# A change to a kernel

A Trainium2 kernel in Tile for eight cores. Each change is traced through the code before it is run; then its result is given, and at the end why.

## The inputs

From the reference program:

~~~python
D_MODEL = 1024
BATCH = 1
SEQ = 512
DEPTH = 1
HEAD_DIM = 64
H_FOX = 8
H_DSA = 8
W_FOX = H_FOX * HEAD_DIM
W_DSA = H_DSA * HEAD_DIM
MIX_WIDTH = W_FOX + W_DSA
H_IDX = 8
D_IDX = 64
TOPK_MAX = 256
Q_BLOCK = 128
EPS = 1e-6
IN_WIDTHS = (
    W_FOX, W_FOX, W_FOX,
    H_FOX,
    W_FOX,
    W_DSA, W_DSA, W_DSA,
    H_IDX * D_IDX,
    D_IDX,
    H_IDX,
    W_DSA,
)
N_IN = sum(IN_WIDTHS)
IN_SPLITS = tuple(int(v) for v in np.cumsum(IN_WIDTHS)[:-1])
kernel_name = "hybrid_fox_dsa_adaln_block"
_drawn_inputs = setup_float32
def setup_float32(seed: int = 0) -> dict:
    key = jax.random.key(0)
    ks = jax.random.split(key, 10)
    f32 = jnp.float32
    x = jax.random.normal(ks[0], (BATCH, SEQ, D_MODEL), f32)
    c = jax.random.normal(ks[1], (BATCH, D_MODEL), f32)
    w_mod = jax.random.normal(ks[2], (DEPTH, D_MODEL, 3 * D_MODEL), f32) * (0.5 * D_MODEL ** -0.5)
    b_mod = jax.random.normal(ks[3], (DEPTH, 3 * D_MODEL), f32) * 0.02
    norm_gain = 1.0 + 0.05 * jax.random.normal(ks[4], (DEPTH, D_MODEL), f32)
    w_in = jax.random.normal(ks[5], (DEPTH, D_MODEL, N_IN), f32) * (D_MODEL ** -0.5)
    b_forget = jax.random.normal(ks[6], (DEPTH, H_FOX), f32) * 0.1
    w_out = jax.random.normal(ks[7], (DEPTH, MIX_WIDTH, D_MODEL), f32) * (MIX_WIDTH ** -0.5)
    final_gain = 1.0 + 0.05 * jax.random.normal(ks[8], (D_MODEL,), f32)
    return {"x": x, "c": c, "w_mod": w_mod, "b_mod": b_mod, "norm_gain": norm_gain,
            "w_in": w_in, "b_forget": b_forget, "w_out": w_out, "final_gain": final_gain}
def setup_float32(seed=0):
    import zlib
    import numpy as np
    out = dict(_drawn_inputs(seed))
    spreads = {}
    factors = {'b_mod': 3.366, 'norm_gain': 2.771, 'b_forget': 8.0}
    for name, (base, spread) in spreads.items():
        noise = np.random.default_rng([zlib.crc32(name.encode()), seed]).standard_normal(out[name].shape)
        drawn = base * np.exp(spread * noise) if base else spread * noise
        out[name] = __import__('jax').numpy.asarray(drawn.astype(out[name].dtype))
    for name, factor in factors.items():
        out[name] = (out[name] * factor).astype(out[name].dtype)
    return out
def setup_inputs():
    return {k: jnp.asarray(v).astype(jnp.bfloat16) for k, v in setup_float32(0).items()}
~~~

## The kernel

This version passes the check below.

~~~python
from contextlib import ExitStack
import numpy as np
import ml_dtypes
import concourse.bass as bass
from concourse import mybir
from concourse.libnrt import PhysicalAddress, get_dma_mask_from_physical, logical_to_physical_core_id
from concourse.masks import make_identity
bf = mybir.dt.bfloat16
f32 = mybir.dt.float32
AF = mybir.ActivationFunctionType
OP = mybir.AluOpType
AX = mybir.AxisListType
EIGHT = ("core_a", "core_b", "hbm")
GROUPS = [list(range(8))]
NEG = -1.0e30
FLOOR = -1.0e29
def input_shard_spec():
    return {
        "x": (None, EIGHT, None),
        "w_mod": (None, None, EIGHT),
        "w_out": (None, EIGHT, None),
    }
O_QA, O_KA, O_VA, O_F, O_GA = 0, 512, 1024, 1536, 1544
O_QB, O_KB, O_VB, O_QI, O_KI, O_WI, O_GB = 2056, 2568, 3080, 3592, 4104, 4168, 4176
def _tables():
    p = np.arange(128)
    sel = np.zeros((128, 2, 4, 8, 16), np.float32)
    for lane in p:
        r = lane % 64
        sel[lane, lane // 64, r // 16, :, r % 16] = 1.0
    r = p % 64
    s = 256 * (p // 64)[:, None] + np.arange(256)[None, :]
    mk = np.zeros((128, 8, 256), np.float32)
    for c in range(8):
        t = 128 * (r // 16) + 16 * c + (r % 16)
        mk[:, c] = np.where(s > t[:, None], NEG, 0.0) + -1e-20 * s
    slope = 2.0 ** (-(np.arange(8) + 1.0))
    al = np.zeros((2, 1040 + 4096), np.float32)
    for h in range(8):
        for b in range(4):
            c = 16 + (h * 4 + b) * 32
            al[:, c : c + 16] = 2.0 ** (-(h + 1.0))
    k = np.arange(512)
    al[0, 1040:] = np.tile(256 * (k // 256), 8)
    al[1, 1040:] = np.tile(k % 256, 8)
    return (
        sel.reshape(128, 1024).astype(ml_dtypes.bfloat16),
        mk.reshape(128, 2048),
        al.astype(ml_dtypes.bfloat16),
    )
WARM0, WARM1, WARM2, WARM3, WARM4, WARM5, WARM6 = 5, 2, 4, 3, 0, 2, 6
def kernel(tc, ins, outs):
    nc = tc.nc
    sel_np, mk_np, al_np = _tables()
    d_sel = nc.inline_tensor(sel_np, "t_sel")
    d_mk = nc.inline_tensor(mk_np, "t_mk")
    d_al = nc.inline_tensor(al_np, "t_al")
    out = outs[0][0]
    with tc.tile_pool(name="sb", bufs=1) as sb, tc.tile_pool(
        name="ps", bufs=1, space=bass.MemoryType.PSUM
    ) as ps, tc.manual_schedule(), ExitStack() as stack:
        def psum(name, tag="mm", bufs=2, dtype=f32):
            return ps.tile([128, 512], dtype, tag=tag, bufs=bufs, name=name)
        def crit(name):
            return psum(name, "c", 1)
        def big(name):
            return psum(name, "big", 4)
        def sbt(shape, dtype, name, **kw):
            return sb.tile(list(shape), dtype, name=name, **kw)
        NSEM = 15
        used = iter(range(NSEM))
        def send(dst, src, pat, kind, stream, **kw):
            recv = cc.sems[next(used)]
            inc = cc.remote_dma_broadcast_einops(dst, src, remote_sem=recv, **{kind: pat}, **kw)
            cc.wait_inc(recv, inc, acquire=[dst])
        def exchange(dst, src, stream):
            send(dst, src.rearrange("d (s r) -> d s r", s=8), "H d S r -> S d H r", "rearrange", stream)
        def by_owner(ap):
            return ap.rearrange("d (s b i) -> d b s i", s=8, b=4)
        def nat(ap):
            return ap.rearrange("d (b s i) -> d b s i", s=8, b=4)
        xT = [sbt([128, 8, 256], bf, "xT%d" % h) for h in range(2)]
        xN = sbt([128, 8, 512], bf, "xN")
        modA = sbt([128, 8, 3], f32, "modA")
        ivA = sbt([128, 8, 4], bf, "ivA")
        RfA = sbt([128, 8, 64], f32, "RfA")
        qio = sbt([128, 8, 64], f32, "qio")
        woA = sbt([128, 8, 1024], bf, "woA")
        vbA = sbt([128, 8, 256], bf, "vbA")
        kbA = sbt([66, 8, 512], bf, "kbA")
        qbo = sbt([64, 8, 64], bf, "qbo")
        sgbo = sbt([128, 8, 64], bf, "sgbo")
        yao = sbt([128, 8, 64], bf, "yao")
        oN = sbt([128, 2, 2, 4, 256], bf, "oN")
        shared = [t[:] for t in (*xT, xN, modA, ivA, RfA, qio, woA, vbA, kbA, qbo, sgbo, yao, oN)]
        cc = stack.enter_context(tc.collective(replica_groups=GROUPS, shared_outs=shared, sems=NSEM))
        wi = ins["w_in"][0].rearrange("(k p) n -> p k n", p=128)
        Wq = sbt([128, 8, 136], bf, "Wq")
        Wa = sbt([128, 8, 128], bf, "Wa")
        Wv = sbt([128, 8, 129], bf, "Wv")
        Wb = sbt([128, 8, 256], bf, "Wb")
        xo = sbt([128, 512], bf, "xo")
        stc = sbt([8, 128], bf, "stc")
        st = sbt([32, 128], bf, "st")
        wm = sbt([128, 8, 384], bf, "wm")
        wms = ins["w_mod"][0].rearrange("(k p) n -> p k n", p=128)
        nc.sync.dma_start(out=wm[:, 0:4, :], in_=wms[:, 0:4, :])
        nc.scalar.dma_start(out=stc[:], in_=ins["c"][0].rearrange("(k p) -> k p", p=128))
        nc.sync.dma_start(out=xo[:], in_=ins["x"][0].rearrange("t (f c) -> (t f) c", f=2))
        nc.sync.dma_start(out=wm[:, 4:8, :], in_=wms[:, 4:8, :])
        nc.scalar.dma_start(out=st[0:8, :], in_=ins["norm_gain"][0].rearrange("(k p) -> k p", p=128))
        nc.scalar.dma_start(out=st[8:32, :], in_=ins["b_mod"][0].rearrange("(k p) -> k p", p=128))
        pid = nc.sync.partition_id()
        def load_w(dst, off, n=64):
            nc.sync.dma_start(out=dst, in_=wi[:, :, bass.ds(pid * n + off, n)])
        nc.sync.dma_start(out=Wq[:, :, 64:128], in_=wi[:, :, O_KI : O_KI + 64])
        load_w(Wq[:, :, 0:64], O_QI)
        zz = sbt([128, 512], bf, "zz")
        nc.vector.memset(zz[:], 0.0)
        dum = sbt([1, 4], f32, "dum")
        nc.scalar.activation(dum[:, 0:1], zz[0:1, 0:1], AF.Tanh)
        ident = sbt([128, 128], bf, "ident")
        make_identity(nc, ident[:])
        pidp = nc.gpsimd.partition_id()
        eps = sbt([128, 1], f32, "eps")
        nc.gpsimd.memset(eps[:], 1e-6)
        expo = sbt([128, 2], f32, "expo")
        nc.gpsimd.memset(expo[:, 0:1], -0.5)
        nc.gpsimd.memset(expo[:, 1:2], 0.5)
        i2f = sbt([128, 64], f32, "i2f")
        nc.vector.tensor_tensor(i2f[:], ident[:, 0:64], ident[:, 64:128], OP.add)
        i4 = sbt([128, 32], f32, "i4")
        nc.vector.tensor_reduce(i4[:], ident[:].rearrange("k (c m) -> k m c", c=4), AX.X, OP.add)
        pair = sbt([128, 4, 32], f32, "pair")
        nc.vector.tensor_copy(pair[:], i4[:].unsqueeze(1).broadcast_to([128, 4, 32]))
        c1 = sbt([4, 1], f32, "c1")
        nc.vector.tensor_copy(c1[:], ident[0:4, 2:3])
        c0 = sbt([4, 1], f32, "c0")
        nc.vector.tensor_scalar(c0[:], c1[:], -1.0, 1.0, OP.mult, OP.add)
        tm0 = sbt([128, 512], bf, "tm0")
        nc.gpsimd.memset(tm0[:], 1.0)
        nc.gpsimd.affine_select(
            tm0[:, 0:128], tm0[:, 0:128], pattern=[[1, 128]], compare_op=OP.is_ge, fill=0.0, base=0, channel_multiplier=-1
        )
        causal = sbt([128, 128], bf, "causal")
        nc.gpsimd.memset(causal[:], 0.0)
        nc.gpsimd.affine_select(
            causal[:], causal[:], pattern=[[-1, 128]], compare_op=OP.is_ge, fill=NEG, base=0, channel_multiplier=1
        )
        i2d = sbt([128, 128], f32, "i2d")
        tok = sbt([128, 2, 64], f32, "tok")
        nc.vector.tensor_copy(tok[:, 0, :], ident[:, 0::2])
        nc.vector.tensor_tensor(tok[:, 1, :], ident[:, 0::2], ident[:, 1::2], OP.add)
        nc.vector.tensor_copy(i2d[:].rearrange("k (t a) -> k t a", a=2), tok[:, 1, :].unsqueeze(2).broadcast_to([128, 64, 2]))
        swap = sbt([128, 2, 64], f32, "swap")
        nc.vector.tensor_copy(swap[:, 0, :], ident[:, 64:128])
        nc.vector.tensor_copy(swap[:, 1, :], ident[:, 0:64])
        qz = sbt([66, 16 + 1024], bf, "qz")
        po = [ps.tile([128, 512], f32, tag="o", bufs=1, name="po0")]
        def warm(n, t):
            for _ in range(n):
                nc.tensor.matmul(t[:], zz[:, 0:128], zz[:], start=True, stop=True)
        warm(WARM6, po[0])
        ptc = psum("ptc", dtype=bf)
        nc.tensor.transpose(ptc[:, 0:8], stc[:], ident[0:8, 0:8])
        cT = sbt([128, 8], f32, "cT")
        nc.vector.tensor_copy(cT[:], ptc[:, 0:8])
        th = sbt([128, 8], f32, "th")
        nc.scalar.activation(th[:], cT[:], AF.Tanh, scale=0.5)
        caf = sbt([128, 8], f32, "caf")
        nc.vector.scalar_tensor_tensor(caf[:], th[:], 1.0, cT[:], OP.add, OP.mult)
        ca = sbt([128, 8, 2], bf, "ca")
        nc.vector.tensor_copy(ca[:, :, 0], caf[:])
        nc.vector.tensor_tensor(ca[:, :, 1], caf[:], ca[:, :, 0], OP.subtract)
        pm = psum("pmod")
        def mod_part(k0):
            for k in range(k0, k0 + 4):
                for j in range(3):
                    nc.tensor.matmul(
                        pm[:, 2 * j : 2 * j + 2], wm[:, k, 128 * j : 128 * j + 128], ca[:, k, :],
                        start=k == 0 and j == 0, stop=k == 7 and j == 2,
                    )
        ptr = psum("ptr", dtype=bf)
        for j in range(4):
            nc.tensor.transpose(ptr[:, 128 * j : 128 * j + 128], xo[:, 128 * j : 128 * j + 128], ident[:])
        xto = sbt([128, 8, 64], bf, "xto")
        ptrv = ptr[:].rearrange("p (j t h) -> p h j t", j=4, h=2)
        sq = sbt([128, 512], bf, "sq")
        ssq = sbt([128, 1], f32, "ssq")
        nc.scalar.activation(sq[:], xo[:], AF.Square, accum_out=ssq[:])
        nc.vector.tensor_copy(xto[:, 0:4, :], ptrv[:, 0])
        nc.scalar.copy(xto[:, 4:8, :], ptrv[:, 1])
        warm(1, po[0])
        mod_part(0)
        mod_part(4)
        pss = crit("pss")
        nc.tensor.matmul(pss[:, 0:1], i2d[:], ssq[:], start=True, stop=True)
        mod = sbt([128, 3], f32, "mod")
        nc.vector.tensor_reduce(mod[:], pm[:, 0:6].rearrange("p (j l) -> p j l", l=2), AX.X, OP.add)
        send(modA[:], mod[:], "R p f -> S p R f", "repeat", "m")
        for h in range(2):
            send(xT[h][:], xto[:, 4 * h : 4 * h + 4, :].rearrange("p k t -> p (k t)"), "R p f -> S p R f", "repeat", "x")
        ms = sbt([128, 1], f32, "ms")
        nc.vector.tensor_scalar(ms[:], pss[:, 0:1], 1.0 / 1024, 1e-6, OP.mult, OP.add)
        warm(WARM1, po[0])
        pst = ps.tile([128, 512], bf, tag="big", bufs=4, name="pst")
        nc.tensor.transpose(pst[:, 0:32], st[:], ident[0:32, 0:32])
        stT = sbt([128, 32], f32, "stT")
        nc.vector.tensor_copy(stT[:], pst[:, 0:32])
        opb = sbt([128, 8], f32, "opb")
        nc.vector.tensor_scalar(opb[:], stT[:, 16:24], 1.0, None, OP.add)
        st2 = sbt([128, 2], f32, "st2")
        nc.gpsimd.tensor_tensor(st2[:], ms[:].broadcast_to([128, 2]), expo[:], OP.pow)
        warm(WARM0, po[0])
        Rf = RfA[:].rearrange("p r t -> p (r t)")
        mk = sbt([128, 256], f32, "mk")
        selt = sbt([128, 1024], bf, "selt")
        wo = sbt([128, 1024], bf, "wo")
        fg = sbt([128, 256], bf, "fg")
        bfg = sbt([128, 1], bf, "bfg")
        modc = sbt([128, 24], f32, "modc")
        nc.vector.tensor_scalar(modc[:].rearrange("p (r j) -> p r j", j=3), modA[:], 0.5, None, OP.mult)
        am = sbt([128, 8], f32, "am")
        nc.vector.tensor_tensor(am[:], modc[:, 8:16], opb[:], OP.add)
        nc.vector.tensor_tensor(am[:], am[:], stT[:, 0:8], OP.mult)
        sh = sbt([128, 8], f32, "sh")
        nc.vector.tensor_tensor(sh[:], modc[:, 0:8], stT[:, 8:16], OP.add)
        shl = sbt([128, 8, 4], bf, "shl")
        nc.vector.tensor_copy(shl[:, :, 0:3], sh[:].unsqueeze(2).broadcast_to([128, 8, 3]))
        xn = sbt([128, 512], bf, "xn")
        nc.vector.tensor_scalar(xn[:], xo[:], st2[:, 0:1], None, OP.mult)
        nc.vector.tensor_tensor(shl[:, :, 3], sh[:], shl[:, :, 0], OP.subtract)
        pso = big("pso")
        nc.tensor.matmul(pso[:, 0:64], st2[:, 0:1].broadcast_to([128, 128]), tok[:, 0, :], start=True, stop=True)
        pbi = psum("pbi")
        for kk in range(8):
            nc.tensor.matmul(pbi[0:4, 0:128], shl[:, kk, :], Wq[:, kk, 0:128], start=kk == 0, stop=kk == 7)
        WH = sbt([128, 8, 136], bf, "WH")
        WL = sbt([128, 8, 136], bf, "WL")
        inv4 = sbt([4, 512], bf, "inv4")
        b4 = sbt([4, 136], bf, "b4")
        xR = sbt([128, 8, 512], bf, "xR")
        xTo = sbt([128, 8, 2, 64], bf, "xTo")
        p1 = crit("p1")
        def xk(k):
            return xT[k // 4][:, :, 64 * (k % 4) : 64 * (k % 4) + 64]
        def heads(ap):
            return ap.rearrange("p (r t) -> p r t", r=8)
        def modulate(k, eng):
            src, dst = xN[:, :, 64 * k : 64 * k + 64], heads(xR[:, k, :])
            if eng is nc.scalar:
                eng.activation(dst, src, AF.Identity, scale=am[:, k : k + 1], bias=sh[:, k : k + 1])
            else:
                eng.tensor_scalar(dst, src, am[:, k : k + 1], sh[:, k : k + 1], OP.mult, OP.add)
        bh = sbt([4, 136], bf, "bh")
        bd = sbt([4, 136], f32, "bd")
        bh0 = sbt([4, 136], f32, "bh0")
        def fold(t, c, d):
            nc.vector.tensor_copy(bh[:, c:d], t[0:4, c:d])
            nc.vector.tensor_scalar(bh0[:, c:d], bh[:, c:d], c0[:], None, OP.mult)
            nc.vector.tensor_tensor(bd[:, c:d], t[0:4, c:d], bh[:, c:d], OP.subtract)
            nc.vector.scalar_tensor_tensor(b4[:, c:d], bd[:, c:d], c1[:], bh0[:, c:d], OP.mult, OP.add)
        for k in range(8):
            nc.scalar.activation(WH[:, k, 0:128], Wq[:, k, 0:128], AF.Copy, scale=am[:, k : k + 1])
            nc.vector.scalar_tensor_tensor(
                WL[:, k, 0:128], Wq[:, k, 0:128], am[:, k : k + 1], WH[:, k, 0:128], OP.mult, OP.subtract
            )
            if k == 1:
                sto = sbt([128, 64], f32, "sto")
                nc.vector.tensor_copy(sto[:], pso[:, 0:64])
                ivo = sbt([128, 4], bf, "ivo")
                nc.vector.tensor_copy(ivo[:], st2[:, 1:2].broadcast_to([128, 4]))
                gb16 = sbt([128, 8], bf, "gb16")
                nc.vector.tensor_tensor(ivo[:, 1:2], st2[:, 1:2], ivo[:, 0:1], OP.subtract)
                nc.vector.tensor_tensor(gb16[:], modc[:, 16:24], stT[:, 24:32], OP.add)
                nc.vector.tensor_copy(Wq[0:1, 0, 128:129], sto[0:1, 0:1])
                nc.sync.dma_start(out=Wq[:, :, 128:136], in_=wi[:, :, O_WI : O_WI + 8])
                send(RfA[:], sto[:], "R p t -> S p R t", "repeat", "st")
                send(ivA[:], ivo[:], "R p f -> S p R f", "repeat", "iv")
            if k == 2:
                xnto = sbt([128, 8, 64], bf, "xnto")
                ptnv = ptn[:].rearrange("p (j t h) -> p h j t", j=4, h=2)
                nc.vector.tensor_copy(xnto[:, 0:4, :], ptnv[:, 0])
            if k == 6:
                nc.scalar.copy(xnto[:, 4:8, :], ptnv[:, 1])
                nc.gpsimd.tensor_copy(xTo[:, :, 1, :], xTo[:, :, 0, :])
                send(xN[:], xnto[:].rearrange("p k t -> p (k t)"), "R p f -> S p R f", "repeat", "xn")
            nc.tensor.matmul(p1[:], WH[:, k, 0:128], xk(k), start=k == 0, stop=False)
            nc.tensor.matmul(p1[:], WL[:, k, 0:128], xk(k), start=False, stop=False)
            if k == 0:
                ptn = psum("ptn", dtype=bf)
                for j in range(4):
                    nc.tensor.transpose(ptn[:, 128 * j : 128 * j + 128], xn[:, 128 * j : 128 * j + 128], ident[:])
                for h in range(2):
                    xTf = xT[h][:].rearrange("p r f -> p (r f)").rearrange("p (b e k q i) -> p e q b k i", b=4, e=2, k=4, q=4)
                    nc.gpsimd.tensor_copy(
                        xTo[:, 4 * h : 4 * h + 4, 0, :].rearrange("p k (b i) -> p b k i", i=16),
                        xTf[:, bass.ds(pidp // 4, 1), bass.ds(pidp % 4, 1)].rearrange("p e q b k i -> p (e q b) k i"),
                    )
            if k == 5:
                pinv = psum("pinv")
                for r in range(8):
                    nc.tensor.matmul(
                        pinv[0:4, 64 * r : 64 * r + 64], ivA[:, r, :], ident[:, 0::2], start=True, stop=True
                    )
        nc.scalar.copy(inv4[:], pinv[0:4, :])
        fold(pbi, 0, 128)
        nc.tensor.matmul(p1[:], b4[:, 0:128], inv4[:], start=False, stop=True)
        pbw = psum("pbw")
        for kk in range(8):
            nc.tensor.matmul(pbw[0:4, 128:136], shl[:, kk, :], Wq[:, kk, 128:136], start=kk == 0, stop=kk == 7)
        aw = sbt([128, 8, 8], f32, "aw")
        nc.vector.tensor_tensor(aw[:], Wq[:, :, 128:136], am[:].unsqueeze(2).broadcast_to([128, 8, 8]), OP.mult)
        nc.vector.tensor_copy(WH[:, :, 128:136], aw[:])
        nc.vector.tensor_tensor(WL[:, :, 128:136], aw[:], WH[:, :, 128:136], OP.subtract)
        invo = sbt([4, 2, 64], bf, "invo")
        for a in range(2):
            nc.gpsimd.tensor_copy(
                invo[:, a].rearrange("o (b i) -> o b i", i=16),
                inv4[:].rearrange("o (b s i) -> o s b i", s=8, i=16)[:, bass.ds(pidp, 1)].rearrange("o s b i -> o (s b) i"),
            )
        qi = sbt([64, 512], f32, "qi")
        nc.scalar.copy(by_owner(qi[:]), nat(p1[0:64, :]))
        exchange(qio[64:128], qi[:], "qi")
        nc.scalar.copy(mk[0:1, 0:1], qi[0:1, 0:1])
        ki = sbt([128, 512], f32, "ki")
        nc.vector.tensor_tensor(ki[64:128, :], p1[64:128, :], Rf[64:128, :], OP.mult)
        fold(pbw, 128, 136)
        nc.scalar.copy(ki[0:64, :], ki[64:128, :])
        gr = []
        for h in range(2):
            pg = crit("pg") if h else big("pg")
            for j in range(4):
                nc.tensor.matmul(
                    pg[:, 128 * j : 128 * j + 128], gb16[:, 4 * h + j : 4 * h + j + 1].broadcast_to([128, 128]), ident[:],
                    start=True, stop=True,
                )
            gr.append(sbt([128, 512], bf, "gr", bufs=2))
            nc.scalar.copy(gr[h][:], pg[:])
        pw = psum("pw")
        for k in range(8):
            lhs = xTo[:, k].rearrange("p a t -> p (a t)")
            nc.tensor.matmul(pw[:, 0:8], lhs, WH[:, k, 128:136], start=k == 0, stop=False)
            nc.tensor.matmul(pw[:, 0:8], lhs, WL[:, k, 128:136], start=False, stop=False)
        nc.tensor.matmul(pw[:, 0:8], invo[:].rearrange("o a t -> o (a t)"), b4[:, 128:136], start=False, stop=True)
        nc.vector.tensor_copy(qio[0:64, 0:4, :], qio[64:128, 0:4, :])
        wown = sbt([128, 4], f32, "wown")
        for e in range(2):
            nc.vector.tensor_copy(wown[64 * e : 64 * e + 64], pw[64 * e : 64 * e + 64, e:8:2])
        modulate(0, nc.gpsimd)
        modulate(2, nc.scalar)
        modulate(3, nc.vector)
        Wd = sbt([128, 4, 64], f32, "Wd")
        for p_ in (2, 0, 3, 1):
            nc.gpsimd.tensor_scalar(Wd[:, p_, :], i2f[:], wown[:, p_ : p_ + 1], None, OP.mult)
        nc.sync.dma_start(out=mk[:], in_=d_mk[:, bass.ds(pid * 256, 256)])
        load_w(Wv[:, :, 0:64], O_VA)
        load_w(Wv[:, :, 64:128], O_VB)
        load_w(Wv[:, :, 128:129], O_F, n=1)
        nc.sync.dma_start(out=bfg[:], in_=ins["b_forget"][:, bass.ds(pid, 1)].broadcast_to([128, 1]))
        load_w(Wa[:, :, 0:64], O_QA)
        load_w(Wa[:, :, 64:128], O_KA)
        nc.sync.dma_start(out=wo[:], in_=ins["w_out"][0])
        for i, o in enumerate([O_QB, O_KB, O_GA, O_GB]):
            load_w(Wb[:, :, 64 * i : 64 * i + 64], o)
        nc.sync.dma_start(out=selt[:], in_=d_sel[:, :])
        nc.sync.dma_start(out=qz[64:66, :], in_=d_al[:, 0:1040])
        nc.sync.dma_start(out=kbA[64:66].rearrange("e h t -> e (h t)"), in_=d_al[:, 1040:5136])
        for q in range(4):
            nc.sync.dma_start(
                out=fg[32 * q : 32 * q + 32, :],
                in_=ins["final_gain"][None, 256 * q : 256 * q + 256].broadcast_to([32, 256]),
            )
        modulate(1, nc.gpsimd)
        rel = sbt([128, 4, 512], f32, "rel")
        tiles = {}
        order = (2, 0, 3, 1)
        for p_ in order:
            t = tiles[p_] = big("sc")
            u = slice(64 * (p_ // 2), 64 * (p_ // 2) + 64)
            nc.tensor.matmul(
                t[:], qio[u, 2 * p_ : 2 * p_ + 2, :].rearrange("d h r -> d (h r)"), ki[u, :], start=True, stop=True
            )
        psc = crit("psc")
        for i, p_ in enumerate(order):
            if i % 2:
                nc.scalar.activation(rel[:, p_, :], tiles[p_][:], AF.Relu)
            else:
                nc.vector.tensor_scalar(rel[:, p_, :], tiles[p_][:], 0.0, None, OP.max)
            if i == 0:
                modulate(4, nc.vector)
                modulate(5, nc.vector)
            if i == 2:
                modulate(6, nc.vector)
                modulate(7, nc.vector)
            for f in range(2):
                nc.tensor.matmul(
                    psc[64 * f : 64 * f + 64, 0:256], Wd[:, p_, :], rel[:, p_, 256 * f : 256 * f + 256],
                    start=i == 0, stop=i == 3,
                )
        nc.vector.memset(qz[0:64], 0.0)
        woS = sbt([128, 1024], bf, "woS")
        for h in range(2):
            nc.gpsimd.tensor_tensor(woS[:, 512 * h : 512 * h + 512], gr[h][:], wo[:, 512 * h : 512 * h + 512], OP.mult)
        mb0 = sbt([128, 128], bf, "mb0")
        nc.vector.tensor_scalar(mb0[:], mk[:, 0:128], FLOOR, NEG, OP.is_lt, OP.mult)
        sc = sbt([128, 256], f32, "sc")
        nc.vector.tensor_tensor(sc[:], psc[:, 0:256], mk[:], OP.add)
        vals = sbt([128, 128], f32, "vals")
        wk = sbt([128, 256], f32, "wk")
        state = dict(cur=sc, i=0)
        def rounds(n, fill=()):
            fill = list(fill)
            for _ in range(n):
                i = state["i"]
                nc.vector.max(vals[:, 8 * i : 8 * i + 8], state["cur"][:])
                if fill:
                    fill.pop(0)()
                if i < 15:
                    nc.vector.match_replace(wk[:], vals[:, 8 * i : 8 * i + 8], state["cur"][:], 2 * NEG)
                    state["cur"] = wk
                    if fill:
                        fill.pop(0)()
                state["i"] = i + 1
            assert not fill
        def proj(w, name):
            t = psum(name)
            for k in range(8):
                nc.tensor.matmul(t[:], w[:, k, :], xR[:, k, :], start=k == 0, stop=k == 7)
            return t
        va = sbt([128, 4, 64], bf, "va")
        vb = sbt([128, 4, 64], bf, "vb")
        pv = [psum("pv") for _ in range(2)]
        for t4 in range(4):
            o = 129 * (t4 % 2)
            for k in range(8):
                nc.tensor.matmul(
                    pv[t4 // 2][:, o : o + 129], xR[:, k, 128 * t4 : 128 * t4 + 128], Wv[:, k, :],
                    start=k == 0, stop=k == 7,
                )
        z = sbt([128, 4], f32, "z")
        for h in range(2):
            pvh = pv[h][:, 0:258].rearrange("p (a d) -> p a d", a=2)
            nc.scalar.activation(
                z[:, 2 * h : 2 * h + 2], pvh[:, :, 128], AF.Identity, bias=bfg[:]
            )
            nc.scalar.copy(va[:, 2 * h : 2 * h + 2], pvh[:, :, 0:64])
            nc.scalar.copy(vb[:, 2 * h : 2 * h + 2], pvh[:, :, 64:128])
        az = sbt([128, 4], f32, "az")
        nc.scalar.activation(az[:], z[:], AF.Abs)
        nc.scalar.activation(az[:], az[:], AF.Exp, scale=-1.0)
        nc.scalar.activation(az[:], az[:], AF.Ln, bias=1.0)
        rz = sbt([128, 4], f32, "rz")
        nc.scalar.activation(rz[:], z[:], AF.Relu, scale=-1.0)
        nlf = sbt([128, 4], f32, "nlf")
        nc.gpsimd.tensor_tensor(nlf[:], az[:], rz[:], OP.add)
        nlb = sbt([128, 2, 4], bf, "nlb")
        nc.gpsimd.tensor_copy(nlb[:, 0, :], nlf[:])
        nc.gpsimd.tensor_tensor(nlb[:, 1, :], nlf[:], nlb[:, 0, :], OP.subtract)
        nc.scalar.activation(dum[:, 1:2], zz[0:1, 0:1], AF.Exp)
        send(vbA[:], vb[:].rearrange("p a d -> p (a d)"), "R p f -> S p R f", "repeat", "vb")
        p2 = proj(Wa, "p2")
        qa = sbt([64, 512], bf, "qa")
        ka = sbt([64, 512], bf, "ka")
        nc.scalar.copy(ka[:], p2[64:128, :])
        nc.scalar.mul(qa[:], p2[0:64, :], 0.125)
        p3 = proj(Wb[:, :, 0:128], "p3")
        qb = sbt([64, 512], bf, "qb")
        nc.scalar.mul(by_owner(qb[:]), nat(p3[0:64, :]), 0.125)
        exchange(qbo[:], qb[:], "qb")
        kb = sbt([128, 512], bf, "kb")
        nc.scalar.copy(kb[64:128], p3[64:128, :])
        send(kbA[0:64], kb[64:128], "R p f -> S p R f", "repeat", "kb")
        send(woA[:], woS[:], "R p f -> S p R f", "repeat", "wo")
        pcu = crit("pcu")
        for i in range(4):
            n = 512 - 128 * i
            for e in range(2):
                nc.tensor.matmul(
                    pcu[:, 128 * i : 512], nlb[:, e, i : i + 1].broadcast_to([128, 128]), tm0[:, 0:n],
                    start=i == 0 and e == 0, stop=i == 3 and e == 1,
                )
        bcu = sbt([128, 512], f32, "bcu")
        nc.scalar.copy(bcu[:], pcu[:])
        fs = []
        for b in range(4):
            n = 128 * (b + 1)
            t = big("fs")
            nc.tensor.matmul(t[:, 0:n], qa[:, 128 * b : 128 * b + 128], ka[:, 0:n], start=True, stop=False)
            nc.tensor.matmul(t[:, n - 128 : n], ident[:], causal[:], start=False, stop=True)
            fs.append(t)
        ptA = sbt([128, 4, 512], bf, "ptA")
        fx = {}
        def fox1(b):
            n = 128 * (b + 1)
            lg = sbt([128, 512], f32, "lg", bufs=4)
            nm = sbt([128, 1], f32, "nm", bufs=4)
            nc.vector.tensor_tensor_reduce(lg[:, 0:n], fs[b][:, 0:n], bcu[:, 0:n], 1.0, NEG, OP.add, OP.max, nm[:])
            nmn = sbt([128, 1], f32, "nmn", bufs=4)
            nc.scalar.mul(nmn[:], nm[:], -1.0)
            pb = sbt([128, 512], bf, "pb", bufs=4)
            rs = sbt([128, 1], f32, "rs", bufs=4)
            nc.scalar.activation(pb[:, 0:n], lg[:, 0:n], AF.Exp, bias=nmn[:], accum_out=rs[:])
            fx[b] = pb, rs
        def fox2(b):
            pb, rs = fx[b]
            rc = sbt([128, 1], f32, "rc", bufs=4)
            nc.vector.reciprocal(rc[:], rs[:])
            dg = sbt([128, 128], bf, "dg", bufs=4)
            if b < 2:
                nc.gpsimd.tensor_scalar(dg[:], ident[:], rc[:], None, OP.mult)
            else:
                nc.scalar.activation(dg[:], ident[:], AF.Copy, scale=rc[:])
            fx[b] = pb, dg
        def fox3(b):
            n = 128 * (b + 1)
            pb, dg = fx[b]
            pt = crit("pt") if b % 2 else psum("pt")
            for j in range(b + 1):
                nc.tensor.matmul(
                    pt[:, 128 * j : 128 * j + 128], pb[:, 128 * j : 128 * j + 128], dg[:], start=True, stop=True
                )
            nc.scalar.copy(ptA[:, 0 : b + 1, 128 * b : 128 * b + 128], pt[:, 0:n].rearrange("p (j q) -> p j q", q=128))
        nc.gpsimd.tensor_copy(
            qz[0:64, 16:1040].rearrange("d (hb i) -> d hb i", i=32)[:, :, 0:16],
            qbo[:].rearrange("d h (b i) -> d (h b) i", i=16),
        )
        rounds(8)
        rounds(1, [lambda: fox1(0), lambda: fox1(1)])
        rounds(1, [lambda: fox1(2), lambda: fox1(3)])
        p4 = psum("p4")
        def p4_part(k0):
            for k in range(k0, k0 + 4):
                nc.tensor.matmul(p4[:], Wb[:, k, 128:256], xR[:, k, :], start=k == 0, stop=k == 7)
        p4_part(0)
        dl, dx = [], {}
        ptB = sbt([128, 4, 8, 4, 16], bf, "ptB")
        def dsa_mask(b, m_):
            n = 128 * (b + 1)
            t = dl[b]
            s0, s1 = selt[:, 128 * b : 128 * b + 128], selt[:, 512 + 128 * b : 640 + 128 * b]
            m = min(n, 256)
            nc.tensor.matmul(t[:, 0:m], s0, m_[:, 0:m], start=False, stop=n <= 256)
            if n > 256:
                nc.tensor.matmul(t[:, 256:n], s1, m_[:, 0 : n - 256], start=False, stop=True)
        for b in range(4):
            n = 128 * (b + 1)
            t = big("dl")
            for e in range(2):
                for p_ in range(4):
                    h = 2 * p_ + e
                    q0 = 16 + (h * 4 + b) * 32 - 16 * e
                    nc.tensor.matmul(
                        t[32 * p_ : 32 * p_ + 32, 0:n], qz[:, q0 : q0 + 32], kbA[:, h, 0:n],
                        start=e == 0, stop=False, tile_position=(0, 32 * p_),
                    )
            dl.append(t)
            if b == 0:
                dsa_mask(0, mb0)
        p4_part(4)
        rounds(1, [lambda: fox2(0), lambda: fox2(1)])
        rounds(1, [lambda: fox2(2), lambda: fox2(3)])
        g2 = sbt([128, 512], f32, "g2")
        g1 = sbt([128, 512], f32, "g1")
        sg = sbt([128, 512], bf, "sg")
        for b in range(4):
            fox3(b)
            if b == 2:
                nc.scalar.activation(g1[:], g1[:], AF.Copy, bias=1.0)
            if b == 1:
                nc.scalar.mul(by_owner(g2[:]), nat(p4[:]), 0.5)
                nc.scalar.activation(by_owner(g1[:]), nat(p4[:]), AF.Tanh, scale=0.5)
        warm(WARM2, po[0])
        nc.gpsimd.tensor_tensor(sg[:], g1[:], g2[:], OP.mult)
        exchange(sgbo[0:64], sg[64:128], "gb")
        def dsa_exp(b):
            n = 128 * (b + 1)
            t = dl[b]
            nm = sbt([128, 1], f32, "nmB", bufs=4)
            nc.vector.tensor_reduce(nm[:], t[:, 0:n], AX.X, OP.max, negate=True)
            pb = sbt([128, 512], bf, "pbB", bufs=4)
            rs = sbt([128, 1], f32, "rsB", bufs=4)
            nc.scalar.activation(pb[:, 0:n], t[:, 0:n], AF.Exp, bias=nm[:], accum_out=rs[:])
            dx[b] = pb, rs
        def dsa_diag(b, eng=nc.vector):
            pb, rs = dx[b]
            rc = sbt([128, 1], f32, "rcB", bufs=4)
            nc.vector.reciprocal(rc[:], rs[:])
            dg = sbt([128, 128], bf, "dgB", bufs=4)
            if eng is nc.scalar:
                eng.activation(dg[:], ident[:], AF.Copy, scale=rc[:])
            else:
                eng.tensor_scalar(dg[:], ident[:], rc[:], None, OP.mult)
            dx[b] = pb, dg
        def dsa_t(b, j0=0, j1=None):
            pb, dg = dx[b]
            pt = big("ptb") if j0 else psum("ptb")
            for j in range(j0, j1 or b + 1):
                nc.tensor.matmul(
                    pt[:, 128 * j : 128 * j + 128], pb[:, 128 * j : 128 * j + 128], dg[:], start=True, stop=True
                )
            return pt
        def dsa_put(b, pt, j0, j1, act):
            dst = ptB[:, j0:j1, :, b, :]
            src = pt[:, 128 * j0 : 128 * j1].rearrange("p (j h i) -> p j h i", h=8, i=16)
            if act:
                nc.scalar.copy(dst, src)
            else:
                nc.vector.tensor_copy(dst, src)
        def out_proj(g, y, w0, last):
            for p_ in range(4):
                for h in range(4):
                    nc.tensor.matmul(
                        po[g][32 * h : 32 * h + 32, 0:256], y(p_), woA[:, w0 + p_, 256 * h : 256 * h + 256],
                        start=False, stop=last and p_ == 3, tile_position=(0, 32 * h),
                    )
        rounds(13 - state["i"])
        rounds(1, [lambda: dsa_exp(0)])
        rounds(1)
        swp = swap[:].rearrange("p a b -> p (a b)")
        psw, psx = psum("psw"), psum("psx")
        nc.tensor.matmul(psw[:, 8:128], swp, vals[:, 0:120][:, ::-1], start=True, stop=True)
        def residual(g):
            for k in range(2):
                for h in range(4):
                    nc.tensor.matmul(
                        po[g][32 * h : 32 * h + 32, 128 * k : 128 * k + 128],
                        xTo[:, 2 * h + k, 0, 32 * g : 32 * g + 32], ident[:],
                        start=k == 0, stop=False, tile_position=(0, 32 * h),
                    )
        residual(0)
        rounds(1)
        nc.tensor.matmul(psx[:, 0:8], swp, vals[:, 120:128][:, ::-1], start=True, stop=True)
        pya = crit("pya")
        for j in range(4):
            nc.tensor.matmul(
                pya[0:64, 128 * j : 512], va[:, j, :], ptA[:, j, 128 * j : 512], start=j == 0, stop=j == 3
            )
        mg = sbt([128, 128], f32, "mg")
        nc.vector.scalar_tensor_tensor(mg[:, 8:128], vals[:, 8:128], FLOOR, psw[:, 8:128], OP.max, OP.max)
        nc.vector.scalar_tensor_tensor(mg[:, 0:8], vals[:, 0:8], FLOOR, psx[:, 0:8], OP.max, OP.max)
        thr = sbt([128, 1], f32, "thr")
        nc.vector.tensor_reduce(thr[:], mg[:], AX.X, OP.min)
        dsa_diag(0, nc.scalar)
        mb = sbt([128, 256], bf, "mb")
        nc.vector.tensor_scalar(mb[:], sc[:], thr[:], NEG, OP.is_lt, OP.mult)
        ya = sbt([64, 512], bf, "ya")
        yc = sbt([64, 512], f32, "yc")
        nc.scalar.copy(by_owner(yc[:]), nat(pya[0:64, :]))
        nc.gpsimd.tensor_tensor(ya[:], yc[:], sg[0:64], OP.mult)
        exchange(yao[0:64], ya[:], "ya")
        nc.gpsimd.tensor_copy(sgbo[64:128, 0::2, :], sgbo[0:64, 1::2, :])
        nc.gpsimd.tensor_copy(yao[64:128, 0::2, :], yao[0:64, 1::2, :])
        for b in (1, 3, 2):
            dsa_mask(b, mb)
        pt0 = dsa_t(0)
        po.append(crit("po1"))
        residual(1)
        warm(WARM3, psum("pwm"))
        def attend(g):
            py = big("py")
            for p_ in range(4):
                for e in range(2):
                    h = 2 * p_ + e
                    nj = 2 * g + 2
                    for j in range(nj):
                        b0 = max(j, 2 * g)
                        nc.tensor.matmul(
                            py[64 * e : 64 * e + 64, 32 * p_ + 16 * (b0 - 2 * g) : 32 * p_ + 32],
                            vbA[:, h, 64 * j : 64 * j + 64],
                            ptB[:, j, h, b0 : 2 * g + 2, :].rearrange("p b i -> p (b i)"),
                            start=j == 0, stop=j == nj - 1,
                        )
            yb = sbt([128, 4, 32], bf, "yb", bufs=2)
            nc.vector.tensor_tensor(
                yb[:], py[:, 0:128].rearrange("p (a r) -> p a r", a=4), sgbo[:, 0::2, 32 * g : 32 * g + 32], OP.mult
            )
            return yb
        fin = {}
        def finish_a(g):
            sq2 = sbt([128, 256], bf, "sq2", bufs=2)
            ssq2 = sbt([128, 1], f32, "ssq2", bufs=2)
            nc.scalar.activation(sq2[:], po[g][:, 0:256], AF.Square, accum_out=ssq2[:])
            pss2 = psum("pss2")
            nc.tensor.matmul(pss2[:, 0:1], pair[:].rearrange("k a r -> k (a r)"), ssq2[:], start=True, stop=True)
            fin[g] = pss2
        def finish_b(g):
            rms = sbt([128, 1], f32, "rms", bufs=2)
            nc.scalar.activation(rms[:], fin[g][:, 0:1], AF.Sqrt, scale=1.0 / 1024, bias=eps[:])
            rstd2 = sbt([128, 1], f32, "rstd2", bufs=2)
            nc.vector.reciprocal(rstd2[:], rms[:])
            on = sbt([128, 256], bf, "on", bufs=2)
            nc.vector.scalar_tensor_tensor(on[:], po[g][:, 0:256], rstd2[:], fg[:], OP.mult, OP.mult)
            fin[g] = on
        osem = {g: cc.sems[next(used)] for g in (0, 1)}
        def to_rank0(g):
            engines = [mybir.EngineType.Pool]
            if g:
                engines.append(mybir.EngineType.SP)
            for arm in tc.SwitchCoreId(engines):
                rank = arm.logical % 8
                phys = [logical_to_physical_core_id(arm.logical - rank + r, arm.node_id_4) for r in range(8)]
                to = PhysicalAddress.from_phys(phys[0], node_id=arm.node_id_4)
                mask = [get_dma_mask_from_physical(p, phys[0]) for p in phys]
                pieces = []
                for h in range(4):
                    for b in range(2):
                        p = 32 * h + 16 * b
                        dst = bass.Dst(oN[16 * rank : 16 * rank + 16, g, b, h, :], rid=to.rid, pnc=to.pnc, write_sem=osem[g].sem)
                        pieces.append(([fin[g][p : p + 16, :]], [dst]))
                cc.remote_dma_fused([bass.RemoteDMATransfer(dma_engine_mask=mask[rank], pieces=pieces)])
                if rank == 0 and g:
                    for w in range(2):
                        cc.wait_inc(osem[w], sum(m.bit_count() for m in mask), acquire=[oN[:, w]])
                        for b in range(2):
                            r0 = 256 * w + 128 * b
                            nc.sync.dma_start(out=out[r0 : r0 + 128, :], in_=oN[:, w, b].rearrange("p h f -> p (h f)"))
        dsa_exp(1)
        dsa_put(0, pt0, 0, 1, True)
        dsa_exp(3)
        dsa_exp(2)
        dsa_diag(1)
        dsa_diag(3)
        pt1 = dsa_t(1)
        warm(WARM4, big("pwm"))
        dsa_put(1, pt1, 0, 2, True)
        pt3 = dsa_t(3, 0, 2), dsa_t(3, 2, 4)
        dsa_diag(2)
        dsa_put(3, pt3[0], 0, 2, True)
        nc.scalar.activation(dum[:, 2:3], zz[0:1, 0:1], AF.Sqrt)
        dsa_put(3, pt3[1], 2, 4, False)
        pt2 = dsa_t(2)
        out_proj(0, lambda p_: yao[:, 2 * p_, 0:32], 0, False)
        dsa_put(2, pt2, 0, 3, False)
        yb0 = attend(0)
        out_proj(1, lambda p_: yao[:, 2 * p_, 32:64], 0, False)
        out_proj(0, lambda p_: yb0[:, p_, :], 4, True)
        yb1 = attend(1)
        finish_a(0)
        out_proj(1, lambda p_: yb1[:, p_, :], 4, True)
        finish_b(0)
        to_rank0(0)
        finish_a(1)
        finish_b(1)
        to_rank0(1)
~~~

## The check

Each version is built for the chip and then run in the instruction-level simulator with its race detector on. The run must end, and the outputs must be finite and agree with the reference within bounds. A version can fail by a data race, a semaphore race, a deadlock, NaN or inf, wrong values, a read of memory that it has not written, or a refusal by the build. The simulator fills memory that was never written with NaN and refuses most reads of bytes that still belong to an earlier tile. Tile gives a tile its slot at its first write; tiles of one tag take their slots in the order in which the code first writes them, while other ready work may be reordered; a deadlock over slots is found when the kernel is built. The race detector takes semaphore waits and drains, with what follows from them, as order. Queue order serves between TensorE's matmuls and transposes, except in the row-tile case below; on another engine it does not order a compute instruction's write after an earlier compute instruction's read, whatever the distance. It also counts as data races, when nothing orders them, two engines on one PSUM bank and 32-partition quadrant, reads included; two matmuls from different row tiles of one tiling mode into one bank and quadrant; and two Pool instructions in which different Q7 cores both read or both write the same 16 partitions, the cores being counted from each operand's start partition. A wait on an engine's compute instruction covers its earlier compute instructions. Most reads of SBUF or PSUM bytes last written under another tensor's name are refused, padding included.

## Change 1, to the kernel above

~~~diff
--- before.py
+++ after.py
@@ -82,7 +82,7 @@
         xT = [sbt([128, 8, 256], bf, "xT%d" % h) for h in range(2)]
         xN = sbt([128, 8, 512], bf, "xN")
         modA = sbt([128, 8, 3], f32, "modA")
-        ivA = sbt([128, 8, 4], bf, "ivA")
+        ivA = sbt([4, 8, 64], bf, "ivA")
         RfA = sbt([128, 8, 64], f32, "RfA")
         qio = sbt([128, 8, 64], f32, "qio")
         woA = sbt([128, 8, 1024], bf, "woA")
@@ -237,7 +237,7 @@
             nc.tensor.matmul(pbi[0:4, 0:128], shl[:, kk, :], Wq[:, kk, 0:128], start=kk == 0, stop=kk == 7)
         WH = sbt([128, 8, 136], bf, "WH")
         WL = sbt([128, 8, 136], bf, "WL")
-        inv4 = sbt([4, 512], bf, "inv4")
+        inv4 = ivA[:].rearrange("o r t -> o (r t)")
         b4 = sbt([4, 136], bf, "b4")
         xR = sbt([128, 8, 512], bf, "xR")
         xTo = sbt([128, 8, 2, 64], bf, "xTo")
@@ -276,8 +276,12 @@
                 nc.vector.tensor_copy(Wq[0:1, 0, 128:129], sto[0:1, 0:1])
                 nc.sync.dma_start(out=Wq[:, :, 128:136], in_=wi[:, :, O_WI : O_WI + 8])
                 send(RfA[:], sto[:], "R p t -> S p R t", "repeat", "st")
-                send(ivA[:], ivo[:], "R p f -> S p R f", "repeat", "iv")
             if k == 2:
+                pio = big("pio")
+                nc.tensor.matmul(pio[0:4, 0:64], ivo[:], ident[:, 0::2], start=True, stop=True)
+                ivt = sbt([4, 64], bf, "ivt")
+                nc.vector.tensor_copy(ivt[:], pio[0:4, 0:64])
+                send(ivA[:], ivt[:], "R o t -> S o R t", "repeat", "iv")
                 xnto = sbt([128, 8, 64], bf, "xnto")
                 ptnv = ptn[:].rearrange("p (j t h) -> p h j t", j=4, h=2)
                 nc.vector.tensor_copy(xnto[:, 0:4, :], ptnv[:, 0])
@@ -297,15 +301,8 @@
                         xTo[:, 4 * h : 4 * h + 4, 0, :].rearrange("p k (b i) -> p b k i", i=16),
                         xTf[:, bass.ds(pidp // 4, 1), bass.ds(pidp % 4, 1)].rearrange("p e q b k i -> p (e q b) k i"),
                     )
-            if k == 5:
-                pinv = psum("pinv")
-                for r in range(8):
-                    nc.tensor.matmul(
-                        pinv[0:4, 64 * r : 64 * r + 64], ivA[:, r, :], ident[:, 0::2], start=True, stop=True
-                    )
-        nc.scalar.copy(inv4[:], pinv[0:4, :])
         fold(pbi, 0, 128)
-        nc.tensor.matmul(p1[:], b4[:, 0:128], inv4[:], start=False, stop=True)
+        nc.tensor.matmul(p1[:], b4[:, 0:128], inv4, start=False, stop=True)
         pbw = psum("pbw")
         for kk in range(8):
             nc.tensor.matmul(pbw[0:4, 128:136], shl[:, kk, :], Wq[:, kk, 128:136], start=kk == 0, stop=kk == 7)
@@ -317,7 +314,7 @@
         for a in range(2):
             nc.gpsimd.tensor_copy(
                 invo[:, a].rearrange("o (b i) -> o b i", i=16),
-                inv4[:].rearrange("o (b s i) -> o s b i", s=8, i=16)[:, bass.ds(pidp, 1)].rearrange("o s b i -> o (s b) i"),
+                inv4.rearrange("o (b s i) -> o s b i", s=8, i=16)[:, bass.ds(pidp, 1)].rearrange("o s b i -> o (s b) i"),
             )
         qi = sbt([64, 512], f32, "qi")
         nc.scalar.copy(by_owner(qi[:]), nat(p1[0:64, :]))
@@ -730,13 +727,13 @@
         nc.scalar.activation(dum[:, 2:3], zz[0:1, 0:1], AF.Sqrt)
         dsa_put(3, pt3[1], 2, 4, False)
         pt2 = dsa_t(2)
-        out_proj(0, lambda p_: yao[:, 2 * p_, 0:32], 0, False)
         dsa_put(2, pt2, 0, 3, False)
         yb0 = attend(0)
-        out_proj(1, lambda p_: yao[:, 2 * p_, 32:64], 0, False)
+        out_proj(0, lambda p_: yao[:, 2 * p_, 0:32], 0, False)
         out_proj(0, lambda p_: yb0[:, p_, :], 4, True)
         yb1 = attend(1)
         finish_a(0)
+        out_proj(1, lambda p_: yao[:, 2 * p_, 32:64], 0, False)
         out_proj(1, lambda p_: yb1[:, p_, :], 4, True)
         finish_b(0)
         to_rank0(0)
~~~

### Trace

1. The hunks in order.
 - `ivA` goes from `[128, 8, 4]` to `[4, 8, 64]` bf16. It stays in `shared`.
 - `inv4` stops being a tile and becomes a view of `ivA`, `"o r t -> o (r t)"`, shape [4, 512].
 - The `iv` send leaves k == 1. At k == 2 there are `pio` (tag `big`, a matmul), `ivt` ([4, 64]), a vector copy and the send.
 - `pinv` (tag `mm`), its eight matmuls and the scalar copy into `inv4` go away. The final `p1` matmul reads the view.
 - The Pool copies into `invo` read the view.
 - `out_proj(0, yao)` moves behind `dsa_put(2)` and `attend(0)`; `out_proj(1, yao)` moves behind `attend(1)` and `finish_a(0)`.

2. Does the new matmul give the values that `pinv` gave? The old output was `pinv[o, 64r + t] = sum_p ivA[p, r, o] * ident[p, 2t]`, which is rank r's `ivo[2t, o]`. The new one is `pio[o, t] = ivo[2t, o]` on the sender. The send then puts rank r's row into `ivA[o, r, t]`. For r = 0, t = 0 this is column 0; for r = 3, t = 5, column 197; for r = 7, t = 63, column 511. The flattened view has the same columns. Partition 2t of `xo` holds token t because of `"t (f c) -> (t f) c"`, and partitions 2t and 2t + 1 hold the same `st2`, since `i2d` sums the pair. Each sum has one nonzero term, a bf16 number times 1.0, so the fp32 result and the copy back to bf16 are exact. The four rows (high, low, high, high) are unchanged.

3. Operand legality. `pio[0:4, 0:64]` has stationary `ivo[:]` [128, 4] and moving `ident[:, 0::2]` [128, 64], both bf16 at partition 0. The output is 256 bytes of one bank. The copy out is on VectorE, which may read PSUM. The final matmul has `b4[:, 0:128]` [4, 128] and `inv4` [4, 512], both from partition 0, both in SBUF. The view merges r (step 64) and t (step 1), so it is one run of 512 elements. The Pool view `"o (b s i) -> o s b i"` with s=8, i=16 gives b=4, and 4 x 8 x 16 = 512. It reads SBUF only.

4. Who writes `ivA` before its first read? Eight ranks each fill 4 partitions x 64 columns, all of [4, 8, 64]. `send` then runs `cc.wait_inc(recv, inc, acquire=[dst])` with `dst = ivA[:]`, and both readers, the last `p1` matmul and the `invo` copies, come after k == 2 in the code. They read the same tile through a view, so the acquire covers them under the right name. No earlier access of `ivA` exists, so an early arrival from a fast peer overwrites nothing.

5. Does the send itself fit? The source `ivt[:]` is [4, 64] and the pattern `"R o t -> S o R t"` has the form of the `st` send, `"R p t -> S p R t"`. The increment is the value the helper returns, so the wait asks for the value that belongs to this send. Whether the helper accepts four partitions is not printed; the Trainium skill's DMA page lets an ordinary copy run on fewer engines when the slowest dimension is small. It names no minimum partition count for such a copy. This remains an unseen line.

6. Semaphore count: m, x, x, st, iv, xn, qi, vb, qb, kb, wo, gb, ya are 13, plus two in `osem`, is 15 = `NSEM`. The order of `next(used)` is st, iv, xn as before. Every send has its own semaphore, so no two sends in the code share one.

7. Tag `big`, four slots. First writes are now `pst`, `pso`, `pio`, `pg`, then four `sc`. `pio` takes a fresh third slot and `pg` the fourth. The `sc` tiles need all four back: `pst` is last read by `stT`, `pso` by `sto`, `pio` by `ivt`, `pg` by the `gr[0]` copy. All four readers stand before the `sc` matmuls and need nothing from them. The later run (`fs`, `dl`, `pwm`, `ptb`, `py`) keeps its order.

8. Tag `mm`, two slots. `pbi` stays open until `fold(pbi, 0, 128)`, `ptn` until the scalar copy at k == 6. Formerly `pinv` had to wait for `ptn`. Now the next is `pbw`, which takes the slot of `ptn` or `pbi`; both have their last reads before it. `pw` follows once another is free. The removal loosens the chain.

9. Could the k == 2 block form a cycle? PE there: k = 0 and k = 1 matmuls of `p1`, then `pio`, then k = 2. Up to `pio` these need `xT`, `WH`/`WL` for k <= 1 and `ivo`. Vector: `ivo` is written at k == 1, then `WL` k = 2, then the wait for `pio`. `pio` does not need `WL` k = 2. Pool: the `xTo` copies and the `st` send precede, then iv waits for `ivt`. Across cores, the `xT` sends stand earlier in every core's code, and no core's iv send needs a peer's iv. No cycle closes. `ptnv` is still built from `ptn`, assigned at k == 0.

10. Is `p1` disturbed by `pio` between its matmuls? `p1` is in tag `c`, `pio` in a separate bank. The Trainium skill's PSUM page limits a `first_mm` clear to the bank of its output, so the open sum in `p1` survives. Vector reads only the `pio` bank, which no later PE write touches before the slot is released.

11. Removal of the scalar copy into `inv4`: it was a producer only for `p1` and `invo`, which now depend on the acquire. `fold(pbi)` and the `b4` write remain on VectorE ahead of the matmul. `invo` is still written for a = 0 and a = 1 in separate column halves on four partitions, by one Q7 core.

12. The moved `out_proj` calls. `po[0]` gets residual (start at k == 0), then yao, then yb0 with stop; the former order of additions within `po[0]` is kept. Between them is `attend(0)` in its own `py` bank. `po[1]` gets residual, yao, yb1 with stop, again in the same order. `finish_a(0)` reads `po[0]` after `out_proj(0, yb0, 4, True)`, and `out_proj(1, ...)` writes `po[1]` in tag `c`, another bank. The `pss2` matmul waits for ScalarE's square, which needs only `po[0]`, so PE cannot stall on its own later work. Column positions (0, 32h) share one row tile.

13. Do the moved reads still have their inputs? `yao` and `woA` were acquired long before, and the Pool copies of `yao[64:128, 0::2, :]` precede. `attend(0)` needs `dsa_put` for b = 0 and 1 only, both printed earlier. `dsa_put(2)` is before `attend(1)`.

14. Space: `ivA` grows from 64 to 1024 bytes per partition, the 1024-byte `inv4` goes, `ivt` adds 128. The net is +64 bytes, which is small.

15. Weighing: slots, banks, semaphores and values all close. The riskiest new access is the read of `ivA` by PE and Pool straight from the landing buffer, closed by `cc.wait_inc(recv, inc, acquire=[dst])`. The residual doubt is a build refusal of a four-partition remote broadcast, which no printed line supports. A pass is expected.

Verdict before the run: it passes the check (chance of passing: 83 in 100).

### Result

The version passed the check.

## Why change 1 passed

A near version deadlocked:

~~~text
concourse.bass_interp.DeadlockException: Deadlock detected!
Tile pio_327 (needed by I-328, InstMatmult from kernel.py::281) is waiting for a slot of tag 'mm' of pool 'ps' (bufs=2); all of that tag's slots are held by pbi_281, ptn_303.
If the tiles on a line above must be live at the same time, raise bufs= for their tag or give some of them another tag.
Core 0, ins I-330, InstTensorCopy from kernel.py::283 deadlocked waiting for instruction I-328, InstMatmult from kernel.py::281 to complete in instruction I-330
[cut]
~~~

From that version to this one:

~~~diff
--- before.py
+++ after.py
@@ -278,5 +278,5 @@
                 send(RfA[:], sto[:], "R p t -> S p R t", "repeat", "st")
             if k == 2:
-                pio = psum("pio")
+                pio = big("pio")
                 nc.tensor.matmul(pio[0:4, 0:64], ivo[:], ident[:, 0::2], start=True, stop=True)
                 ivt = sbt([4, 64], bf, "ivt")
~~~

The change could most easily have broken on PSUM slots, at `pio` inside `if k == 2:`. There `pbi` waits for `fold(pbi, 0, 128)` after the loop, and `ptn` for the `xnto` copies at k == 2 and k == 6.

The near version wrote `pio = psum("pio")`, tag `mm` with two slots. Its message says all slots are "held by pbi_281, ptn_303", and that I-330, an InstTensorCopy, waits for the matmul I-328. That copy is the write of `ivt`: the hunk starts at line 278, so line 281 is the `pio` matmul and line 283 the copy. Under `tc.manual_schedule()`, VectorE has it before the first `xnto` copy and before the fold. So `pio` waits for readers queued behind its own reader.

`pio = big("pio")` prevents this. Of four `big` slots only `pst` and `pso` have been used, so `pio` takes the third and `pg` the fourth. The four `sc` tiles then reuse slots whose readers stand earlier.

The old `pinv` also used `mm`, but at k == 5: its slot came from `ptn`, last read by the ScalarE copy at k == 6, which did not need `pinv`.

The deciding rule, that a tile waits for a slot until its holder's readers are done, comes from the message and the stated slot rules.

The trace in hindsight. The forecast was right. Step 7 decided it, by counting `pst`, `pso`, `pio`, `pg` into four slots. Steps 8 and 9 supported it, with both `mm` tiles open and the VectorE order free of a cycle. The near version's message confirms that `pbi` and `ptn` hold both `mm` slots at that point. Recounts agree: 13 sends plus 2 in `osem` make 15, and 960 - 1024 + 128 gives +64 bytes. Step 5 rested on a helper that is not printed; the run settles that the build and simulator accept a four-partition broadcast here, while its behaviour on a chip was not run.

To carry over. When a new PSUM tile is placed between the write and the last read of other tiles, count the live tiles of its tag at that point, and if they fill the tag's slots, check that for at least one holder none of the remaining reads is queued behind the new tile's write or its own reader, or needs anything that is.
